# A change to a kernel

A Trainium2 kernel in raw Bass. Each change is traced through the code before it is run; then its result is given, and at the end why.

## The inputs

From the reference program:

~~~python
D_MODEL = 1024
BATCH = 1
SEQ = 256
DEPTH = 1
DEC_BATCH = 1
DEC_SEQ = 512
PAST_LEN = 128
MIX_WIDTH = D_MODEL
HG_HEADS = 4
HG_KEY_DIM = 128
HG_VAL_DIM = (MIX_WIDTH // 2) // HG_HEADS
HG_FWIDTH = HG_HEADS * HG_KEY_DIM
HG_WIDTH = HG_HEADS * HG_VAL_DIM
HG_CHUNK = 64
DA_HEADS = 4
DA_QK_DIM = 64
DA_VAL_DIM = 2 * DA_QK_DIM
DA_QK_WIDTH = DA_HEADS * 2 * DA_QK_DIM
DA_WIDTH = DA_HEADS * DA_VAL_DIM
ROT_DIM = DA_QK_DIM // 4
ROPE_THETA = 500000.0
Q_BLOCK = 128
N_EXPERTS = 16
CAPACITY_FACTOR = 2
D_FF = 2816
NORM_EPS = 1e-6
IN_WIDTHS = (HG_FWIDTH, HG_FWIDTH, HG_FWIDTH, HG_WIDTH, HG_WIDTH, DA_QK_WIDTH, DA_QK_WIDTH, DA_WIDTH)
IN_WIDTH = HG_FWIDTH * 3 + HG_WIDTH * 2 + DA_QK_WIDTH * 2 + DA_WIDTH
kernel_name = "hymba_hgrn2_diffattn_ec_moe_encoder"
_drawn_inputs = setup_inputs
def setup_inputs(seed: int = 0) -> dict:
    key = jax.random.key(seed)
    ks = jax.random.split(key, 20)
    def nrm(k, shape, scale):
        return jax.random.normal(k, shape, jnp.float32) * scale
    def gain(k, shape):
        return 1.0 + 0.02 * jax.random.normal(k, shape, jnp.float32)
    return {
        "x_prompt": nrm(ks[0], (BATCH, SEQ, D_MODEL), 1.0),
        "x_sample": nrm(ks[1], (DEC_BATCH, DEC_SEQ, D_MODEL), 1.0),
        "norm1_w": gain(ks[2], (DEPTH, D_MODEL)),
        "w_in": nrm(ks[3], (DEPTH, D_MODEL, IN_WIDTH), D_MODEL ** -0.5),
        "hg_lb_fwd": nrm(ks[4], (DEPTH + 1, HG_FWIDTH), 0.1),
        "hg_lb_bwd": nrm(ks[5], (DEPTH + 1, HG_FWIDTH), 0.1),
        "hg_norm_w": gain(ks[6], (DEPTH, HG_VAL_DIM)),
        "q_norm_w": gain(ks[7], (DEPTH, DA_QK_DIM)),
        "k_norm_w": gain(ks[8], (DEPTH, DA_QK_DIM)),
        "lambda_q1": nrm(ks[9], (DEPTH, DA_QK_DIM), 0.1),
        "lambda_k1": nrm(ks[10], (DEPTH, DA_QK_DIM), 0.1),
        "lambda_q2": nrm(ks[11], (DEPTH, DA_QK_DIM), 0.1),
        "lambda_k2": nrm(ks[12], (DEPTH, DA_QK_DIM), 0.1),
        "subln_w": gain(ks[13], (DEPTH, DA_VAL_DIM)),
        "w_out": nrm(ks[14], (DEPTH, MIX_WIDTH, D_MODEL), MIX_WIDTH ** -0.5),
        "norm2_w": gain(ks[15], (DEPTH, D_MODEL)),
        "router_w": nrm(ks[16], (DEPTH, D_MODEL, N_EXPERTS), D_MODEL ** -0.5),
        "w1": nrm(ks[17], (DEPTH, N_EXPERTS, D_MODEL, D_FF), D_MODEL ** -0.5),
        "w3": nrm(ks[18], (DEPTH, N_EXPERTS, D_MODEL, D_FF), D_MODEL ** -0.5),
        "w2": nrm(ks[19], (DEPTH, N_EXPERTS, D_FF, D_MODEL), D_FF ** -0.5),
    }
def setup_inputs(seed=0):
    import zlib
    import numpy as np
    out = dict(_drawn_inputs(seed))
    spreads = {}
    factors = {'hg_lb_fwd': 8.0,
     'hg_lb_bwd': 8.0,
     'hg_norm_w': 4.407,
     'q_norm_w': 3.783,
     'k_norm_w': 4.399,
     'lambda_q1': 5.688,
     'lambda_k1': 8.0,
     'subln_w': 3.867,
     'norm2_w': 4.108,
     'lambda_q2': 7.163,
     'lambda_k2': 8.0}
    for name, (base, spread) in spreads.items():
        noise = np.random.default_rng([zlib.crc32(name.encode()), seed]).standard_normal(out[name].shape)
        drawn = base * np.exp(spread * noise) if base else spread * noise
        out[name] = __import__('jax').numpy.asarray(drawn.astype(out[name].dtype))
    for name, factor in factors.items():
        out[name] = (out[name] * factor).astype(out[name].dtype)
    return out
~~~

## The kernel

This version passes the check below. Parts that the changes do not touch are left out, as marked.

~~~python
from contextlib import ExitStack
import numpy as np
import concourse.bass as bass
from concourse import mybir
F32 = mybir.dt.float32
F32R = mybir.dt.float32r
U32 = mybir.dt.uint32
U8 = mybir.dt.uint8
ALU = mybir.AluOpType
ACT = mybir.ActivationFunctionType
AX = mybir.AxisListType
P = 128
D = 1024
KT = D // P
PROMPT, SAMPLE = 256, 512
T = PROMPT + SAMPLE
TILES = T // P
PROMPT_TILES = PROMPT // P
HEADS = 4
HW = HEADS * P
EPS = 1e-6
QK_DIM = 64
LAM_INIT = 0.2
HC = 256
PIECES = 8 * HW // HC
FM_PIECES = 3 * HW // HC
ORDER = [2, 3, 4, 5, 0, 1]
SAMPLE_TILES = 4
FIRST_TILE = [2, 2, 2, 2, 0, 0]
KEY_TILES = [4, 4, 4, 4, 2, 2]
FM_UNITS = 3 * HEADS
TM_UNITS = (PIECES - FM_PIECES) * TILES
COLUMNS = [0, 1, 2, 3, 4, 5, 10, 11, 12, 13, 6, 7, 8, 9, 14, 15]
QK_UNITS = 4 * TILES
QK_HALVES = QK_UNITS // 3
QK_BUFS = 3
HG_PIECES = (6, 7)
LEVELS = [64, 32, 16, 8, 4, 2, 1]
NL = len(LEVELS)
STEPS = 1 + NL
GROUP = 2
PREPS = [(step, g * GROUP + i) for g in range(HEADS // GROUP) for step in range(STEPS + 1) for i in range(GROUP)]
LUS = [u for u in PREPS if u[0] < STEPS]
KEY_BUFS = 3
SPARSE = 8
PREP_AT = [3 * (i + 1) for i in range(SPARSE)] + [26 + i * 34 // 28 for i in range(len(PREPS) - SPARSE)]
LU_AT = [PREP_AT[PREPS.index(u)] for u in LUS]
PRODUCTS = {2: 0, 4: 384, 8: 576, 16: 672, 32: 720, 64: 744}
STAGES = 4
STATE_UNITS = [(0, 0), (1, 1), (0, 2), (1, 5), (0, 3), (1, 4), (0, 4), (1, 3)]
ATT_UNITS = TILES * HEADS
GLA_AT = 2
OUT_AT = 12
# ... lines 54 to 61 stand in the diff
FT = FF // P
CAP_P, CAP_S = 2 * PROMPT // EXPERTS, 2 * SAMPLE // EXPERTS
CAPS = [CAP_S, CAP_P]
WIDTHS = [SAMPLE, PROMPT]
SAMPLE_ROUNDS = CAP_S // 8
ROUNDS_DURING = 4
SLOTS = CAP_P + CAP_S
BLOCK_W = [1024, 1024, 768]
BLOCK_AT = [0, 1024, 2048]
BLOCK_KT = [[3, 3, 2], [3, 3, 2], [4, 4]]
NB = len(BLOCK_W)
UP = [(b, m, sum(BLOCK_KT[b][:i]), n) for b in range(NB) for m in range(2) for i, n in enumerate(BLOCK_KT[b])]
W2_KT = [3, 2, 3, 3, 3, 2, 3, 3]
W2_AT = [sum(W2_KT[:j]) for j in range(len(W2_KT))]
CHUNKS = len(UP) + len(W2_KT)
FIRST = {(b, m): min(c for c, u in enumerate(UP) if u[:2] == (b, m)) for b in range(NB) for m in range(2)}
LAST = {(b, m): max(c for c, u in enumerate(UP) if u[:2] == (b, m)) for b in range(NB) for m in range(2)}
RING = 6
SPLIT = 3
EARLY = 2
CHUNK = 3 * D
HALVES = [[(BLOCK_AT[b] // P + g * BLOCK_W[b] // (2 * P), BLOCK_W[b] // (2 * P)) for g in range(2)] for b in range(NB)]
HID_AT = {LAST[b, 1] + 2 + g: (b, g) for b in range(NB) for g in range(2)}
XE_AT = {len(UP) + 3: 0, len(UP) + 4: 1}
T_PER_EXPERT = 2 * NB + 2
def build(nc, x, norm1, w_in, lbf, lbb, hgw, qw, kw, lams, subw, w_out, norm2, rw, w1, w3, w2,
          ident_d, masks_d, cos_d, sin_d, out, tm_d, qk_d, xt_d):
    perm = ExitStack()
    def sb(stack, name, shape, dt=F32, side="left"):
        return stack.enter_context(nc.sbuf_tensor(name, shape, dt, side=side))
    def sem(name):
        return perm.enter_context(nc.semaphore(name))
    ident = sb(perm, "ident", [P, P])
    norm_w = sb(perm, "head_norm_w", [P, 2, P])
    qk_w = sb(perm, "qk_norm_w", [P, 2, QK_DIM])
    cos = sb(perm, "cos", [P, TILES, 8])
    sin = sb(perm, "sin", [P, TILES, 8])
    lam4 = sb(perm, "lambda_rows", [P, 4, QK_DIM])
    lam_p = sb(perm, "lambda_products", [P, 2, QK_DIM])
    lam_s = sb(perm, "lambda_sums", [P, 2])
    neg_lam = sb(perm, "neg_lambda", [P, 1])
    lb_raw = sb(perm, "lb_raw", [P, 2, 2, HEADS])
    lb_max = sb(perm, "lb_max", [P, 2, HEADS])
    lb = sb(perm, "lb", [P, 2, HEADS])
    one_minus_lb = sb(perm, "one_minus_lb", [P, 2, HEADS])
    token = sb(perm, "token", [SLOTS, EXPERTS], U32)
# ... lines 108 to 117 left out
    exp_sum = sb(perm, "exp_sum", [P, ATT_UNITS, 2])
    exp_r = sb(perm, "exp_r", [P, ATT_UNITS, 2])
    eps_sq = sb(perm, "eps_squares", [P, TILES, HEADS])
    chunk_decay = sb(perm, "chunk_decay", [P, HEADS, 2, TILES])
    left0, right = ExitStack(), ExitStack()
    raw_w = sb(left0, "raw_w", [P, KT, HC])
    qk_raw = [sb(left0, f"qk_raw{i}", [P, 3, HC]) for i in range(QK_BUFS)]
    stage = [sb(left0, f"stage{i}", [P, HC]) for i in range(STAGES)]
    sq = [sb(left0, f"sq{i}", [P, HC]) for i in range(2)]
    first = ExitStack()
    x_in = sb(first, "x_in", [P, TILES, D])
    x_scaled = sb(first, "x_scaled", [P, TILES, D])
    norm1_bc = sb(first, "norm1_bc", [P, D])
    first.close()
    left0.close()
    mixed_stack = ExitStack()
    mixed = sb(mixed_stack, "mixed", [P, TILES, D])
    gla = ExitStack()
    gate = sb(gla, "gate", [P, HEADS, 2, T])
    keys = sb(gla, "keys", [P, HEADS, 2, T])
    q_fm = sb(gla, "q_fm", [P, HEADS, T])
    att_t = sb(gla, "att_t", [P, HEADS, T])
    lev = ExitStack()
    masks = sb(lev, "masks", [P, NL, P], U8)
    rope_t = sb(lev, "rope_t", [P, 4, 3, 4, 8])
    before = ExitStack()
    q_sig = [sb(before, f"q_sigmoid{i}", [P, T]) for i in range(2)]
    masks_f = sb(before, "masks_f", [P, NL, P])
    before.close()
    products = sb(lev, "products", [P, GROUP, 2, T])
    key_mix = [sb(lev, f"key_mix{i}", [P, T]) for i in range(KEY_BUFS)]
    lev.close()
    states = sb(gla, "states", [P, len(STATE_UNITS), HW])
    gla.close()
    xh = sb(right, "x_high", [P, KT, T], F32R, "right")
    xlo = sb(right, "x_low", [P, KT, T], F32R, "right")
    wh, wl = [None, None], [None, None]
    for i in (1, 0):
        wh[i] = sb(right, f"w_high{i}", [P, KT, HC], F32R, "right")
        wl[i] = sb(right, f"w_low{i}", [P, KT, HC], F32R, "right")
    right.close()
    att = ExitStack()
    v_tm = sb(att, "v_tm", [P, TILES, HW], side="right")
    av = sb(att, "av", [P, TILES, HW], side="right")
    probs = [sb(att, f"probs{i}", [P, 2, 512], side="right") for i in range(PROBS)]
# ... lines 163 to 172 stand in the diff
    wol = sb(outp, "wo_low", [P, KT, D], F32R)
# ... lines 174 to 185 stand in the diff
    lmax = sb(outp, "logit_max", [P, TILES])
    lexp = sb(outp, "logit_exp", [P, TILES, EXPERTS])
    lsum = sb(outp, "logit_sum", [P, TILES])
    aff = sb(outp, "affinity", [P, TILES, EXPERTS])
    aff_t = [[sb(outp, f"affinity_t{g}{i}", [EXPERTS, WIDTHS[g]]) for i in range(2)] for g in range(2)]
    top = [sb(outp, f"top_values{g}", [EXPERTS, CAPS[g]]) for g in range(2)]
    top_i = [sb(outp, f"top_tokens{g}", [EXPERTS, CAPS[g]], U32) for g in range(2)]
    slot_gate = sb(outp, "slot_gate", [EXPERTS, SLOTS])
    slot_token = [sb(outp, f"slot_token{g}", [EXPERTS, (CAP_S, SLOTS)[g]]) for g in range(2)]
    outp.close()
    mixed_stack.close()
    moe = ExitStack()
    ring = [sb(moe, f"ring{i}", [P, CHUNK], side="right") for i in range(RING)]
    hid = sb(moe, "hid", [SLOTS, FF])
    hid_h = sb(moe, "hid_high", [P, FT, SLOTS], F32R)
    hid_l = sb(moe, "hid_low", [P, FT, SLOTS], F32R)
    xe = sb(moe, "xe", [SLOTS, D])
    xeh = sb(moe, "xe_high", [P, KT, SLOTS], F32R)
    xel = sb(moe, "xe_low", [P, KT, SLOTS], F32R)
    y_sb = sb(moe, "y_rows", [SLOTS, D])
    ch = [sb(moe, f"chunk_high{i}", [P, CHUNK], F32R) for i in (2, 0, 1)]
    ch = ch[1:] + ch[:1]
    cl = [sb(moe, f"chunk_low{i}", [P, CHUNK], F32R) for i in range(SPLIT)]
    pair = [perm.enter_context(nc.psum_tensor(f"pair{i}", [P, 1024], F32)) for i in range(4)]
    PA, PB, PC, PD = pair
    ident_in = sem("ident_in")
    norm1_in = sem("norm1_in")
    consts_in = sem("consts_in")
    lb_in = sem("lb_in")
    masks_in = sem("masks_in")
    masks_done = sem("masks_done")
    norm2_in = sem("norm2_in")
    x_tile_in = [sem(f"x_tile_in{i}") for i in range(TILES)]
    w_in_sem = [sem(f"w_piece_in{i}") for i in range(2)]
    table_in = sem("table_input")
    x_mean = sem("x_mean_squares")
    setup_v = sem("setup_v")
    setup_a = sem("setup_a")
    x_sq = sem("x_sq")
    x_std = sem("x_std")
    x_rstd = sem("x_rstd")
    xs_ready = sem("xs_ready")
    x_t = sem("x_t")
    xh_done = sem("xh_done")
    xl_done = sem("xl_done")
    wh_done = sem("w_high_done")
    wl_done = sem("w_low_done")
    fm_mm = sem("fm_mm")
    fm_act = sem("fm_act")
    q_done = sem("q_done")
    f_done = sem("f_done")
    k_done = sem("k_done")
    tm_mm = sem("tm_mm")
    tm_ev = sem("tm_ev")
    stage_full = sem("stage_full")
    stage_out = [sem(f"stage_out{i}") for i in range(STAGES)]
    sq_full = sem("sq_full")
    sq_used = sem("sq_used")
    prep_done = sem("level_prepared")
    prod_done = sem("block_products")
    key_mixed = sem("keys_mixed")
# ... lines 247 to 257 stand in the diff
    qk_t = sem("qk_transposed")
    qk_ev = sem("qk_evacuated")
    kd_t = sem("kdec_transposed")
    kd_ev = sem("kdec_evacuated")
    u_mm = sem("update_mm")
    s_done = sem("state_done")
    sc_mm = sem("scores_mm")
    mx_done = sem("score_max")
    ex_done = sem("score_exp")
    pd_v = sem("probs_v")
    pd_rdy = sem("probs_ready")
    pt_mm = sem("probs_transposed")
    pt_ev = sem("probs_t_evacuated")
    pv_mm = sem("pv_mm")
    ao_ev = sem("attention_out")
    go_mm = sem("gla_mm")
    go_ev = sem("gla_out")
    o_sq = sem("out_squares")
    o_red = sem("out_squares_used")
    g_sq = sem("gla_squares")
    g_red = sem("gla_squares_used")
    o_std = sem("out_std")
    o_v = sem("out_v")
    o_eps = sem("out_eps_squares")
    wo_in = [sem(f"wo_in{i}") for i in range(2)]
    woh_done = sem("wo_high_done")
    wol_done = sem("wo_low_done")
    xa_in = [sem(f"x_again_in{i}") for i in range(2)]
    hg_in = [sem(f"hg_in{i}") for i in range(2)]
    mix_v = sem("mix_v")
    mix_rdy = sem("mix_ready")
    mt_mm = sem("mix_transposed")
    mth_done = sem("mix_high_done")
    mtl_done = sem("mix_low_done")
    wo_mm = sem("wo_mm")
    h_done = sem("h_done")
    h_sq = sem("h_squares")
    h_out = [sem(f"h_out{t}") for t in range(TILES)]
    h_mean = sem("h_mean_squares")
    h_std = sem("h_std")
    h_rstd = sem("h_rstd")
    rw_done = sem("router_w_scaled")
    xt_done = sem("xt_done")
    xt_out = sem("xt_out")
    ht_mm = sem("h_transposed")
    ht_a = sem("h_t_first_half_evacuated")
# ... lines 304 to 311 left out
    slots_v = sem("slots_filled")
    slots_t = sem("slots_transposed")
    route_done = sem("route_done")
    raw_in = [sem(f"chunk_in{i}") for i in range(RING)]
    ch_done = sem("chunk_high_done")
    cl_done = sem("chunk_low_done")
    early_low = sem("early_chunk_low_done")
    used = sem("chunks_used")
    silu_done = sem("silu_done")
    hid_done = sem("hid_done")
    t_mm = sem("t_mm")
    th_done = sem("t_high_done")
    tl_done = sem("t_low_done")
    xe_in = sem("xe_in")
    y_ev = sem("y_evacuated")
    y_out = sem("y_scattered")
    y_free = sem("y_rows_free")
    NCONST = 7
    def tile(t):
        return slice(t * P, (t + 1) * P)
    def mixes_to(i):
        return sum(1 for step, _ in LUS[:i + 1] if step > 0)
    def products_to(i):
        step, h = PREPS[i]
        return sum(1 for s, _ in PREPS[:PREPS.index((step - 1, h)) + 1] if 1 <= s < STEPS)
    def across(buf, h, m, t=None):
        at = buf[:, h, 0, :]
        t0, n = (0, T) if t is None else (t * P, P)
        return bass.AP(at.tensor, at.offset + t0, [list(at.ap[0]), [2 * m, n // (2 * m)], [T + m, 2], [1, m]])
    def split_slot_free(hc):
        old = hc - 2
        return (fm_mm, 2 * old + 2) if old < FM_PIECES else (tm_mm, TILES * (old - FM_PIECES + 1))
    def scores_of(a):
        return pair[a % 2]
    KDEC, GLA = PC[:, 0:512], PC[:, 512:1024]
    PV, PT = PD[:, 0:512], PD[:, 512:1024]
    LOGITS = PC[:, 512:512 + EXPERTS]
    def mix_bank():
        return PC[:, :].rearrange("p (k n) -> p k n", k=KT)
    def h_bank(half):
        return PD[:, half * 512:(half + 1) * 512].rearrange("p (k n) -> p k n", k=4)
    def chunk_view(buf, c):
        k, n = (UP[c][3], BLOCK_W[UP[c][0]]) if c < len(UP) else (W2_KT[c - len(UP)], D)
        return buf[:, 0:k * n].rearrange("p (k n) -> p k n", k=k)
    def chunk_size(c):
        return UP[c][3] * BLOCK_W[UP[c][0]] if c < len(UP) else W2_KT[c - len(UP)] * D
# ... lines 358 to 366 stand in the diff
            src = (w1, w3)[m].rearrange("e d n -> (e d) n")[bass.ds(e * D + (ahead * D + k0 * P), n * P),
                                                            BLOCK_AT[b]:BLOCK_AT[b] + BLOCK_W[b]]
        else:
            j = c - len(UP)
            src = w2.rearrange("e f n -> (e f) n")[bass.ds(e * FF + (ahead * FF + W2_AT[j] * P), W2_KT[j] * P), :]
        src = src.rearrange("(k p) n -> p k n", p=P)
        sp.dma_start(chunk_view(ring[c % RING], c), src).then_inc(raw_in[c % RING], 16)
    block = perm.enter_context(nc.Block())
    @block.sync
    def _(sp):
        with nc.allow_non_contiguous_dma(reason="small constants in a transposed layout"):
            for i, t in enumerate(ORDER):
                sp.dma_start(x_in[:, t, :], x[tile(t), :]).then_inc(x_tile_in[t], 16)
                if i == 1:
                    sp.dma_start(ident[:, :], ident_d).then_inc(ident_in, 16)
                    sp.dma_start(norm1_bc[:, :], norm1.partition_broadcast(P)).then_inc(norm1_in, 16)
            load_piece(sp, 0)
            for i, w in enumerate((hgw, subw)):
                sp.dma_start(norm_w[:, i, :], w.partition_broadcast(P)).then_inc(consts_in, 16)
            for i, w in enumerate((qw, kw)):
                sp.dma_start(qk_w[:, i, :], w.partition_broadcast(P)).then_inc(consts_in, 16)
            sp.dma_start(cos[:, :, :], cos_d).then_inc(consts_in, 16)
            sp.dma_start(sin[:, :, :], sin_d).then_inc(consts_in, 16)
            sp.dma_start(lam4[:, :, :], lams.partition_broadcast(P)).then_inc(consts_in, 16)
            for i, d_lb in enumerate((lbf, lbb)):
                for r in range(2):
                    sp.dma_start(lb_raw[:, i, r, :], d_lb[r, :].rearrange("(h k) -> k h", k=P)).then_inc(lb_in, 16)
            sp.wait_ge(x_t, TILES)
            sp.dma_start(masks_f[:, :, :], masks_d).then_inc(masks_in, 16)
            for hc in range(FM_PIECES + 1):
                sp.wait_ge(wl_done, hc + 1)
                load_piece(sp, hc + 1)
            for n in range(TM_UNITS + 9):
                if n < TM_UNITS and n % TILES == 1 and FM_PIECES + 2 + n // TILES < PIECES:
                    sp.wait_ge(wl_done, FM_PIECES + 2 + n // TILES)
                    load_piece(sp, FM_PIECES + 2 + n // TILES)
                if n == TM_UNITS - TILES + 1:
# ... lines 404 to 411 stand in the diff
                    sp.wait_ge(stage_full, m + 1)
                    sp.dma_start(tm_d[tile(n % TILES), c0:c0 + HC], stage[m % STAGES][:, :]).then_inc(stage_out[m % STAGES], 16)
                if n >= 8 and (n - 8) % 3 == 0 and (n - 8) // 3 < QK_HALVES:
                    q = (n - 8) // 3
                    piece, half = divmod(q, 2)
                    rows = qk_d[bass.ds((piece // 2 * HEADS + piece % 2 * 2) * P, 2 * P), half * 3 * P:(half + 1) * 3 * P]
                    sp.wait_ge(qk_ev, q + 1)
                    sp.dma_start(rows.rearrange("(j p) n -> p j n", p=P),
# ... lines 420 to 431 stand in the diff
            for k in range(2):
                sp.dma_start(hg[k][:, :], tm_d[tile(ORDER[k]), HW:2 * HW]).then_inc(hg_in[k], 16)
                sp.dma_start(x_again[k][:, :], x[tile(ORDER[k]), :]).then_inc(xa_in[k], 16)
            for k in range(2, KT):
                sp.wait_ge(wol_done, k - 1)
                sp.dma_start(wo_raw[k % 2][:, :], w_out[tile(k), :]).then_inc(wo_in[k % 2], 16)
            sp.wait_ge(o_red, TILES)
            sp.dma_start(norm2_bc[:, :], norm2.partition_broadcast(P)).then_inc(norm2_in, 16)
            sp.dma_start(rw_sb[:, :, :], rw.rearrange("(k p) e -> p k e", p=P)).then_inc(norm2_in, 16)
            with nc.allow_non_contiguous_dma(reason="one vector in a transposed layout"):
                sp.dma_start(norm2_t[:, :], norm2.rearrange("(k p) -> p k", p=P)).then_inc(norm2_in, 16)
            for t in range(TILES):
                if t >= 1:
                    load_chunk(sp, 0, t - 1)
                if t + 2 < TILES:
                    sp.wait_ge(mix_rdy, t + 1)
                    sp.dma_start(hg[t % 2][:, :], tm_d[tile(ORDER[t + 2]), HW:2 * HW]).then_inc(hg_in[t % 2], 16)
                sp.wait_ge(h_done, t + 1)
                sp.dma_start(out[tile(ORDER[t]), :], mixed[:, t, :]).then_inc(h_out[t], 16)
                if t + 2 < TILES:
                    sp.dma_start(x_again[t % 2][:, :], x[tile(ORDER[t + 2]), :]).then_inc(xa_in[t % 2], 16)
                if t >= 1:
                    sp.wait_ge(xt_done, t)
                    sp.dma_start(xt_d[tile(ORDER[t - 1]), :], mixed[:, t - 1, :]).then_inc(xt_out, 16)
            sp.wait_ge(xt_done, TILES)
            sp.dma_start(xt_d[tile(ORDER[TILES - 1]), :], mixed[:, TILES - 1, :]).then_inc(xt_out, 16)
            for c in range(EARLY):
                sp.wait_ge(early_low, c + 1)
                load_chunk(sp, 0, c + RING)
            sp.wait_ge(route_done, 3)
            load_chunk(sp, 0, RING - 1)
            with sp.Fori(0, EXPERTS - 1) as e:
                for c in range(EARLY, CHUNKS + EARLY):
                    sp.wait_ge(cl_done, e * CHUNKS + (c + 1))
                    load_chunk(sp, e, (c + RING) % CHUNKS, (c + RING) // CHUNKS)
            for c in range(EARLY, CHUNKS - RING):
                sp.wait_ge(cl_done, (EXPERTS - 1) * CHUNKS + c + 1)
                load_chunk(sp, EXPERTS - 1, c + RING)
    @block.tensor
    def _(pe):
        def split_mm(dst, a_high, a_low, b_high, b_low, first, last):
            pe.matmul(dst, a_high, b_high, start=first, stop=False)
            pe.matmul(dst, a_high, b_low, start=False, stop=False)
            return pe.matmul(dst, a_low, b_high, start=False, stop=last)
        pe.wait_ge(ident_in, 16)
        for i, t in enumerate(ORDER):
# ... lines 478 to 480 left out
            for k in range(KT):
                mm = pe.transpose(pair[2 + i % 2][:, tile(k)], x_scaled[:, t, tile(k)], ident[:, :])
            mm.then_inc(x_t, 1)
        for u in range(FM_UNITS):
# ... lines 485 to 492 left out
            dst = pair[u % 2]
            cols = slice((u % 2) * P, (u % 2 + 1) * P)
            for d0, d1, x0, x1, tiles in ((0, SAMPLE, PROMPT, T, SAMPLE_TILES), (512, 512 + PROMPT, 0, PROMPT, TILES)):
                if u == 0:
                    pe.wait_ge(xl_done, tiles)
                for k in range(KT):
                    mm = split_mm(dst[:, d0:d1], wh[hc % 2][:, k, cols], wl[hc % 2][:, k, cols],
                                  xh[:, k, x0:x1], xlo[:, k, x0:x1], k == 0, k == KT - 1)
            mm.then_inc(fm_mm, 1)
        def token_major(n):
# ... lines 503 to 507 left out
            dst = PC[:, (n % 2) * 512:(n % 2) * 512 + HC]
            for k in range(KT):
                mm = split_mm(dst, xh[:, k, tile(t)], xlo[:, k, tile(t)], wh[hc % 2][:, k, :],
                              wl[hc % 2][:, k, :], k == 0, k == KT - 1)
            mm.then_inc(tm_mm, 1)
        def pairs_of_level(i):
            step, h = LUS[i]
            m = 1 << max(step - 1, 0)
            dst = pair[i % 2]
# ... lines 517 to 525 left out
            for t in range(TILES):
                at = dst[:, t // 3 * 512 + t % 3 * P:t // 3 * 512 + t % 3 * P + P]
                query = q_fm[:, h, tile(t)] if step <= 1 else across(gate, h, m, t)
                mm = pe.matmul(at, key_mix[i % KEY_BUFS][:, tile(t)], query, start=True, stop=True)
            mm.then_inc(lu_mm, 1)
        def transpose_qk(q):
# ... lines 532 to 534 left out
            for j in range(2):
                for i in range(3):
                    mm = pe.transpose(PD[:, tile(3 * j + i)], qk_raw[q % QK_BUFS][:, i, tile(j)], ident[:, :])
            mm.then_inc(qk_t, 1)
        for n in range(TM_UNITS + 2):
            if n < TM_UNITS:
                token_major(n)
            if n - 1 in LU_AT:
                pairs_of_level(LU_AT.index(n - 1))
            if n >= 6 and n % 3 == 0 and (n - 6) // 3 < QK_HALVES:
                transpose_qk((n - 6) // 3)
        def transpose_kdec(w):
            d, t = STATE_UNITS[w]
            if w == 0:
                pe.wait_ge(prep_done, len(PREPS))
                pe.wait_ge(tm_ev, TM_UNITS)
            else:
                pe.wait_ge(kd_ev, w)
            for h in range(HEADS):
                mm = pe.transpose(KDEC[:, tile(h)], keys[:, h, d, tile(t)], ident[:, :])
            mm.then_inc(kd_t, 1)
        def updates(w):
            d, t = STATE_UNITS[w]
            pe.wait_ge(kd_ev, w + 1)
            if w == 0:
                pe.wait_ge(v_in, 16)
            else:
                pe.wait_ge(s_done, w)
            for h in range(HEADS):
                mm = pe.matmul(GLA[:, tile(h)], kdec_tm[w % KDEC_BUFS][:, tile(h)], v_tm[:, t, tile(h)], start=True, stop=True)
            mm.then_inc(u_mm, 1)
        def hgrn_out(i):
            t = ORDER[i]
            if i >= 1:
                pe.wait_ge(go_ev, i)
            else:
                pe.wait_ge(s_done, len(STATE_UNITS))
                pe.wait_ge(lu_ev, len(LUS))
            for h in range(HEADS):
                terms = [(att_t[:, h, tile(t)], v_tm[:, t, tile(h)])]
                if (0, t - 1) in STATE_UNITS:
                    terms.append((gate[:, h, 1, tile(t)], states[:, STATE_UNITS.index((0, t - 1)), tile(h)]))
                if (1, t + 1) in STATE_UNITS:
                    terms.append((gate[:, h, 0, tile(t)], states[:, STATE_UNITS.index((1, t + 1)), tile(h)]))
                for j, (a, b) in enumerate(terms):
                    mm = pe.matmul(GLA[:, tile(h)], a, b, start=j == 0, stop=j == len(terms) - 1)
            mm.then_inc(go_mm, 1)
# ... lines 582 to 598 stand in the diff
            if a == 0:
                pe.wait_ge(qk_ev, QK_HALVES)
            else:
                pe.wait_ge(pt_ev, a)
            for k in range(KEY_TILES[a // HEADS]):
                mm = pe.transpose(PT[:, tile(k)], probs[a % PROBS][:, 0, tile(k)], ident[:, :])
            mm.then_inc(pt_mm, 1)
        def values(a):
# ... lines 607 to 613 stand in the diff
                mm = pe.matmul(PV[:, tile(h)], probs_t[a % 2][:, tile(k)],
                               av[:, FIRST_TILE[i] + k, tile(h)], start=k == 0, stop=k == KEY_TILES[i] - 1)
            mm.then_inc(pv_mm, 1)
        for a in range(ATT_UNITS + 3):
            if a < ATT_UNITS:
                scores(a)
            if 0 <= a - GLA_AT < len(STATE_UNITS):
                transpose_kdec(a - GLA_AT)
            if 2 <= a < ATT_UNITS + 2:
                transpose_probs(a - 2)
            if 0 <= a - GLA_AT - 1 < len(STATE_UNITS):
                updates(a - GLA_AT - 1)
            if 0 <= a - OUT_AT < TILES:
                hgrn_out(a - OUT_AT)
            if a >= 3:
                values(a - 3)
        def transpose_mix(t):
            pe.wait_ge(mix_rdy, t + 1)
            if t == 0:
                pe.wait_ge(go_ev, TILES)
            else:
                pe.wait_ge(mtl_done, t)
            if t >= 3:
                pe.wait_ge(lg_ev, t - 2)
            for k in range(KT):
                mm = pe.transpose(PC[:, tile(k)], mixed[:, t, tile(k)], ident[:, :])
            mm.then_inc(mt_mm, 1)
        def transpose_h(t):
            pe.wait_ge(h_done, t + 1)
            if t == 0:
                pe.wait_ge(pt_ev, ATT_UNITS)
                pe.wait_ge(ao_ev, TILES)
            else:
                pe.wait_ge(ht_a, t)
                pe.wait_ge(ht_v, t)
            for k in range(KT):
                mm = pe.transpose(PD[:, tile(k)], mixed[:, t, tile(k)], ident[:, :])
            mm.then_inc(ht_mm, 1)
        def logits(t):
            pe.wait_ge(ht_a, t + 1)
            pe.wait_ge(ht_v, t + 1)
            pe.wait_ge(mtl_done, min(t + 3, TILES))
            if t == 0:
                pe.wait_ge(rw_done, 1)
            else:
                pe.wait_ge(lg_ev, t)
            for k in range(KT):
                mm = pe.matmul(LOGITS, xtt[t % 2][:, k, :], rw_sb[:, k, :], start=k == 0, stop=k == KT - 1)
            mm.then_inc(lg_mm, 1)
        def transpose_affinity(g):
            t0, t1 = GROUPS[g]
# ... lines 665 to 669 left out
            for t in range(t0, t1):
                mm = pe.transpose(PC[0:EXPERTS, tile(t - t0)], aff[:, t, :], ident[:, :])
            mm.then_inc(rt_t, 1)
        transpose_mix(0)
        transpose_mix(1)
        for t in range(TILES):
# ... lines 676 to 682 left out
            for k in range(KT):
# ... lines 684 to 689 left out
                if t == SAMPLE_TILES and k == KT - 1:
                    transpose_affinity(0)
                for half in range(2):
                    cols = slice(half * 512, (half + 1) * 512)
                    mm = split_mm(pair[t % 2][:, cols], mth[t % 2][:, k, :], mtl[t % 2][:, k, :],
                                  woh[:, k, cols], wol[:, k, cols], k == 0, k == KT - 1)
            mm.then_inc(wo_mm, 1)
# ... lines 697 to 706 left out
        TB = (PC[:, 0:512], PC[:, 512:1024])
        def transpose_rows(j, value):
            if j == 0:
                pe.wait_ge(xe_in, value)
            for k in range(4):
                mm = pe.transpose(TB[j][:, k * SLOTS:(k + 1) * SLOTS], xe[:, tile(4 * j + k)],
                                  ident[0:SLOTS, 0:SLOTS])
            mm.then_inc(t_mm, 1)
# ... lines 715 to 717 left out
        def expert(e, last):
            for c in range(CHUNKS):
                pe.wait_ge(cl_done, e * CHUNKS + (c + 1))
                hi, lo = chunk_view(ch[c % SPLIT], c), chunk_view(cl[c % SPLIT], c)
                if c < len(UP):
                    b, m, k0, n = UP[c]
# ... lines 724 to 729 left out
                    for k in range(n):
                        for c0 in range(0, BLOCK_W[b], 512):
                            cols = slice(c0, min(c0 + 512, BLOCK_W[b]))
                            mm = split_mm((PA, PB)[m][0:SLOTS, cols], xeh[:, k0 + k, :], xel[:, k0 + k, :],
                                          hi[:, k, cols], lo[:, k, cols], k0 + k == 0, k0 + k == KT - 1)
                else:
# ... lines 736 to 743 left out
                    for k in range(W2_KT[j]):
                        kk = W2_AT[j] + k
                        for half in range(2):
                            cols = slice(half * 512, (half + 1) * 512)
                            mm = split_mm(PD[0:SLOTS, cols], hid_h[:, kk, :], hid_l[:, kk, :],
                                          hi[:, k, cols], lo[:, k, cols], kk == 0, kk == FT - 1)
                mm.then_inc(used, 1)
                if c in HID_AT:
                    b, g = HID_AT[c]
                    k0, n = HALVES[b][g]
                    pe.wait_ge(hid_done, e * NB + (b + 2))
                    pe.wait_ge(tl_done, e * T_PER_EXPERT + (1 + 2 * b + g))
                    for i in range(n):
                        mm = pe.transpose(TB[g][:, i * SLOTS:(i + 1) * SLOTS], hid[:, tile(k0 + i)],
                                          ident[0:SLOTS, 0:SLOTS])
                    mm.then_inc(t_mm, 1)
# ... lines 760 to 766 left out
    def _(act):
# ... lines 768 to 772 left out
        def squares(i):
            t = ORDER[i]
# ... lines 775 to 779 left out
        def x_high(i):
            act.wait_ge(x_t, i + 1)
            act.activation(xh[:, :, tile(ORDER[i])], pair[2 + i % 2][:, :].rearrange("p (k n) -> p k n", k=KT),
# ... lines 783 to 798 left out
        for u in range(FM_UNITS):
# ... lines 800 to 802 left out
            if u < HEADS:
                if u >= 2:
                    act.wait_ge(q_done, u - 1)
                dst = q_sig[u % 2][:, :]
            else:
                dst = gate[:, u % HEADS, 2 - u // HEADS, :]
            if u == 0:
                act.wait_ge(x_t, TILES)
            act.activation(dst[:, PROMPT:T], pair[u % 2][:, 0:SAMPLE], ACT.Sigmoid)
            act.activation(dst[:, 0:PROMPT], pair[u % 2][:, 512:512 + PROMPT], ACT.Sigmoid).then_inc(fm_act, 1)
# ... lines 813 to 863 left out
        def evac_kdec(w):
            act.wait_ge(kd_t, w + 1)
            if w >= KDEC_BUFS:
                act.wait_ge(u_mm, w - KDEC_BUFS + 1)
            act.activation(kdec_tm[w % KDEC_BUFS][:, :], KDEC, ACT.Copy).then_inc(kd_ev, 1)
# ... lines 869 to 883 left out
        def exponentials(a):
# ... lines 885 to 888 left out
            for c in range(2):
                ins = act.activation(probs[a % PROBS][:, c, 0:n], scores_of(a)[:, c * 512:c * 512 + n], ACT.Exp,
# ... lines 891 to 898 left out
        def w_out_high(k):
            act.wait_ge(wo_in[k % 2], 16 * (k // 2 + 1))
            act.activation(woh[:, k, :], wo_raw[k % 2][:, :], ACT.Copy).then_inc(woh_done, 1)
# ... lines 902 to 941 left out
        def router_exp(g):
            t0, t1 = GROUPS[g]
            act.wait_ge(rt_v, 7 * g + 3)
            act.activation(lexp[:, t0:t1, :], logit[:, t0:t1, :], ACT.Exp).then_inc(rt_exp, 1)
        mix_high(0)
        mix_high(1)
        for t in range(TILES):
# ... lines 949 to 954 left out
            if t == SAMPLE_TILES - 1:
                router_exp(0)
        router_exp(1)
        TB = (PC[:, 0:512], PC[:, 512:1024])
# ... lines 959 to 967 left out
        def expert(e, last):
            for cc in range(2, CHUNKS + 2):
# ... lines 970 to 977 left out
                if c in HID_AT:
                    b, g = HID_AT[c]
                    k0, n = HALVES[b][g]
                    act.wait_ge(t_mm, e * T_PER_EXPERT + (3 + 2 * b + g))
                    act.activation(hid_h[:, k0:k0 + n, :], TB[g][:, 0:n * SLOTS].rearrange("p (k n) -> p k n", k=n),
# ... lines 983 to 1003 left out
    def _(dve):
# ... lines 1005 to 1008 left out
        def mean_and_rstd(g):
            two = slice(2 * g, 2 * g + 2)
            dve.wait_ge(x_sq, 2 * g + 2)
            dve.tensor_scalar(stat1[:, two], stat1[:, two], 1.0 / D, EPS, ALU.mult, ALU.add).then_inc(x_mean, 1)
# ... lines 1013 to 1015 left out
        def scale(i):
            t = ORDER[i]
            dve.scalar_tensor_tensor(out=x_scaled[:, t, :], in0=x_in[:, t, :], scalar=rstd1[:, i:i + 1],
                                     in1=norm1_bc[:, :], op0=ALU.mult, op1=ALU.mult).then_inc(xs_ready, 1)
        def x_low(i):
            dve.wait_ge(xh_done, i + 1)
            dve.tensor_tensor(xlo[:, :, tile(ORDER[i])], pair[2 + i % 2][:, :].rearrange("p (k n) -> p k n", k=KT),
                              xh[:, :, tile(ORDER[i])].bitcast(F32), ALU.subtract).then_inc(xl_done, 1)
# ... lines 1024 to 1066 left out
        for u in range(FM_UNITS):
# ... lines 1068 to 1070 left out
            if u < HEADS:
                for d0, d1, p0 in ((PROMPT, T, 0), (0, PROMPT, 512)):
# ... lines 1073 to 1088 left out
        def block_products(h, d, m):
            v = gate[:, h, d, :] if m == 1 else products[:, h % GROUP, d, PRODUCTS[m]:PRODUCTS[m] + T // m]
            v = v.rearrange("p (b s) -> p b s", s=2)
            return [v[:, :, s:s + 1].to_broadcast([P, T // (2 * m), m]) for s in range(2)]
        def double_products(h, m):
            v = gate[:, h, :, :] if m == 1 else products[:, h % GROUP, :, PRODUCTS[m]:PRODUCTS[m] + T // m]
            v = v.rearrange("p d (b s) -> p d b s", s=2)
            dst = chunk_decay[:, h, :, :] if 2 * m == P else products[:, h % GROUP, :, PRODUCTS[2 * m]:PRODUCTS[2 * m] + T // (2 * m)]
            dve.tensor_tensor(dst, v[:, :, :, 0], v[:, :, :, 1], ALU.mult).then_inc(prod_done, 1)
# ... lines 1098 to 1101 left out
        def widen_queries(h, m):
# ... lines 1103 to 1105 left out
            factor = bass.AP(f.tensor, f.offset + at + 1, [list(f.ap[0]), [2, T // (2 * m)], [T - 1, 2], [0, m]])
            return dve.tensor_tensor(own, own, factor, ALU.mult)
        def prepare(i):
# ... lines 1109 to 1122 left out
            elif step == 2:
# ... lines 1124 to 1129 left out
                ins = dve.tensor_tensor(bass.AP(g.tensor, g.offset, [list(g.ap[0]), [T + 1, 2], [2, T // 2]]),
                                        bass.AP(q.tensor, q.offset, [list(q.ap[0]), [1, 2], [2, T // 2]]),
                                        bass.AP(f.tensor, f.offset + PRODUCTS[2], [list(f.ap[0]), [T, 2], [1, T // 2]]),
# ... lines 1133 to 1140 left out
        def merge(i):
# ... lines 1142 to 1145 left out
            dst = att_t[:, h, :].rearrange("p (g t n) -> p g t n", g=2, n=P)
            src = pair[i % 2][:, :].rearrange("p (g n) -> p g n", g=2)[:, :, 0:384].rearrange("p g (t n) -> p g t n", n=P)
            if step == 0:
                mask = ident[:, :].unsqueeze(1).unsqueeze(1).to_broadcast([P, 2, 3, P])
                ins = dve.tensor_tensor(dst, src, mask, ALU.mult)
            else:
                mask = masks[:, NL - step, :].unsqueeze(1).unsqueeze(1).to_broadcast([P, 2, 3, P])
                ins = dve.copy_predicated(dst, mask, src)
# ... lines 1154 to 1166 left out
        def qk_norm(q):
# ... lines 1168 to 1171 left out
            rows = qk_raw[q % QK_BUFS][:, :, :].rearrange("p t (g n) -> p t g n", n=QK_DIM)
            dve.tensor_tensor(rows, rows, qk_rstd[:, t, g].unsqueeze(3).to_broadcast([P, 3, 4, QK_DIM]), ALU.mult).then_inc(qk_v, 1)
# ... lines 1174 to 1177 left out
            x1, x2 = rows[:, :, :, 0:8], rows[:, :, :, 8:16]
# ... lines 1179 to 1218 left out
        def score_max(a):
            n = KEY_TILES[a // HEADS] * P
            dve.wait_ge(sc_mm, a + 1)
            dve.tensor_reduce(neg_max[:, a, :], scores_of(a)[:, :].rearrange("p (c n) -> p c n", c=2)[:, :, 0:n],
# ... lines 1223 to 1262 left out
        for a in range(ATT_UNITS + 4):
# ... lines 1264 to 1274 left out
            if 0 <= a - WO_AT - 1 < KT:
                k = a - WO_AT - 1
                dve.wait_ge(woh_done, k + 1)
                dve.tensor_tensor(wol[:, k, :], wo_raw[k % 2][:, :], woh[:, k, :].bitcast(F32), ALU.subtract).then_inc(wol_done, 1)
# ... lines 1279 to 1307 left out
        def h_mean_square(t):
            dve.wait_ge(h_sq, t + 1)
            dve.tensor_scalar(stat2[:, t:t + 1], stat2[:, t:t + 1], 1.0 / D, EPS, ALU.mult, ALU.add).then_inc(h_mean, 1)
# ... lines 1311 to 1319 left out
        def router_logits(g):
            t0, t1 = GROUPS[g]
            own = logit[:, t0:t1, :]
            dve.wait_ge(lg_ev, t1)
            dve.tensor_reduce(lmax[:, t0:t1], own, AX.X, ALU.max).then_inc(rt_v, 1)
            dve.wait_ge(rt_v, 7 * g + 1)
            dve.tensor_tensor(own, own, lmax[:, t0:t1].unsqueeze(2).to_broadcast([P, t1 - t0, EXPERTS]),
                              ALU.subtract).then_inc(rt_v, 1)
            dve.wait_ge(rt_v, 7 * g + 2)
            dve.wait_ge(h_rstd, t1)
            dve.tensor_tensor(own, own, rstd2[:, t0:t1].unsqueeze(2).to_broadcast([P, t1 - t0, EXPERTS]),
                              ALU.mult).then_inc(rt_v, 1)
        def router_affinity(g):
            t0, t1 = GROUPS[g]
            dve.wait_ge(rt_exp, g + 1)
            dve.tensor_reduce(lsum[:, t0:t1], lexp[:, t0:t1, :], AX.X, ALU.add).then_inc(rt_v, 1)
            dve.wait_ge(rt_v, 7 * g + 4)
            dve.reciprocal(lsum[:, t0:t1], lsum[:, t0:t1]).then_inc(rt_v, 1)
            dve.wait_ge(rt_v, 7 * g + 5)
            dve.tensor_tensor(aff[:, t0:t1, :], lexp[:, t0:t1, :],
                              lsum[:, t0:t1].unsqueeze(2).to_broadcast([P, t1 - t0, EXPERTS]), ALU.mult).then_inc(rt_ready, 1)
            dve.sem_inc(rt_v, 2)
        def affinity_columns(g):
            dve.wait_ge(rt_t, g + 1)
            dve.tensor_copy(aff_t[g][0][:, :], PC[0:EXPERTS, 0:WIDTHS[g]]).then_inc(top_v[g], 1)
# ... lines 1345 to 1357 left out
        for t in range(SAMPLE_TILES - 1):
# ... lines 1359 to 1366 left out
        t = SAMPLE_TILES - 1
# ... lines 1368 to 1408 left out
        dve.tensor_scalar(slot_token[0][:, :], top_i[0][:, :], float(PROMPT), None, ALU.add).then_inc(slots_v, 1)
# ... lines 1410 to 1414 left out
        TB = (PC[:, 0:512], PC[:, 512:1024])
# ... lines 1416 to 1424 left out
        def expert(e, last):
            for cc in range(2, CHUNKS + 2):
# ... lines 1427 to 1435 left out
                if c in HID_AT:
                    b, g = HID_AT[c]
                    k0, n = HALVES[b][g]
                    dve.wait_ge(th_done, e * T_PER_EXPERT + (3 + 2 * b + g))
                    dve.tensor_tensor(hid_l[:, k0:k0 + n, :], TB[g][:, 0:n * SLOTS].rearrange("p (k n) -> p k n", k=n),
                                      hid_h[:, k0:k0 + n, :].bitcast(F32), ALU.subtract).then_inc(tl_done, 1)
# ... lines 1442 to 1452 left out
    def _(pool):
        def gather(e):
            pool.indirect_dma_start(out=xe[:, :], out_offset=None, in_=xt_d,
                                    in_offset=bass.IndirectOffsetOnAxis(ap=token[:, e:e + 1], axis=0),
                                    bounds_check=T - 1).then_inc(xe_in, 16)
# ... lines 1458 to 1465 left out
        for e in range(EXPERTS):
# ... lines 1467 to 1470 left out
            pool.indirect_dma_start(out=out, out_offset=bass.IndirectOffsetOnAxis(ap=token[:, e:e + 1], axis=0),
                                    in_=y_sb[:, :], in_offset=None, bounds_check=T - 1,
# ... lines 1473 to 1475 left out
    moe.close()
    perm.close()
def constants():
# ... lines 1479 to 1485 left out
    position = np.concatenate([np.arange(PROMPT), np.arange(SAMPLE)]).astype(np.float32)
    angle = (position[:, None] * inv_freq[None, :]).reshape(TILES, P, half).transpose(1, 0, 2)
    return ident, masks, np.ascontiguousarray(np.cos(angle)), np.ascontiguousarray(np.sin(angle))
def kernel(**inputs):
# ... lines 1490 to 1508 left out
    out = nc.dram_tensor("y", (T, D), F32, kind="ExternalOutput").ap()
    tm_d = nc.dram_tensor("projected", (T, 5 * HW), F32).ap()
    qk_d = nc.dram_tensor("queries_and_keys", (2 * HEADS * P, T), F32).ap()
    xt_d = nc.dram_tensor("moe_rows", (T, D), F32).ap()
    build(nc, *aps, out, tm_d, qk_d, xt_d)
    y = run_bass_kernel_spmd(nc, [arrays], core_ids=[0]).results[0]["y"]
    return y[None, :PROMPT], y[None, PROMPT:]
~~~

## The check

Each version is built for the chip and then run in the instruction-level simulator with its race detector on. The run must end, and the outputs must be finite and agree with the reference within bounds. A version can fail by a data race, a semaphore race, a deadlock, NaN or inf, wrong values, a read of memory that it has not written, or a refusal by the build. The simulator fills memory that was never written with NaN and refuses most reads of bytes that still belong to an earlier tile. The race detector takes semaphore waits and drains, with what follows from them, as order. Queue order serves between TensorE's matmuls and transposes, except in the row-tile case below; on another engine it does not order a compute instruction's write after an earlier compute instruction's read, whatever the distance. It also counts as data races, when nothing orders them, two engines on one PSUM bank and 32-partition quadrant, reads included; two matmuls from different row tiles of one tiling mode into one bank and quadrant; and two Pool instructions in which different Q7 cores both read or both write the same 16 partitions, the cores being counted from each operand's start partition. A wait on an engine's compute instruction covers its earlier compute instructions. Most reads of SBUF or PSUM bytes last written under another tensor's name are refused, padding included.

## Change 1, to the kernel above

~~~diff
--- before.py
+++ after.py
@@ -54,8 +54,7 @@
 WO_AT = OUT_AT + TILES + 1
 NORM_AT = ATT_UNITS
 PROBS = 3
-KDEC_BUFS = 4
-EARLY_HEADS = 2
+KDEC_BUFS = 6
 EXPERTS = 16
 GROUPS = [(0, SAMPLE_TILES), (SAMPLE_TILES, TILES)]
 FF = 2816
@@ -163,10 +162,9 @@
     probs_t = [sb(att, f"probs_t{i}", [P, 512], side="right") for i in range(2)]
     kdec_tm = [sb(att, f"kdec_tm{i}", [P, HW], side="right") for i in range(KDEC_BUFS)]
     sq_o = sb(att, "sq_o", [P, D], side="right")
-    qt, kt_ = [None] * HEADS, [None] * HEADS
-    for h in (2, 3, 0, 1):
-        qt[h] = sb(att, f"q_t{h}", [P, T], side="right")
-        kt_[h] = sb(att, f"k_t{h}", [P, T], side="right")
+    qk_t_of = {(g, m, h): sb(att, f"{'qk'[m]}_t{g}{h}", [P, WIDTHS[g]], side="right")
+               for g in (1, 0) for m in range(2) for h in range(HEADS)}
+    qt, kt_ = [[[qk_t_of[g, m, h] for h in range(HEADS)] for g in range(2)] for m in range(2)]
     att.close()
     outp = ExitStack()
     woh = sb(outp, "wo_high", [P, KT, D], F32R)
@@ -174,12 +172,12 @@
     hg = [sb(outp, f"hg{i}", [P, HW]) for i in range(2)]
     x_again = [sb(outp, f"x_again{i}", [P, D]) for i in range(2)]
     mth = [sb(outp, f"mix_high{i}", [P, KT, P], F32R) for i in range(2)]
+    raw_out = ExitStack()
+    wo_raw = [sb(raw_out, f"wo_raw{i}", [P, D]) for i in range(2)]
+    raw_out.close()
     mtl = [sb(outp, f"mix_low{i}", [P, KT, P], F32R) for i in range(2)]
     norm2_t = sb(outp, "norm2_t", [P, KT])
     rw_sb = sb(outp, "router_w", [P, KT, EXPERTS])
-    raw_out = ExitStack()
-    wo_raw = [sb(raw_out, f"wo_raw{i}", [P, D]) for i in range(2)]
-    raw_out.close()
     xtt = [sb(outp, f"h_t{i}", [P, KT, P]) for i in range(2)]
     norm2_bc = sb(outp, "norm2_bc", [P, D])
     logit = sb(outp, "logit", [P, TILES, EXPERTS])
@@ -247,11 +245,11 @@
     lu_mm = sem("level_mm")
     lu_ev = sem("level_merged")
     v_in = sem("v_in")
-    av_in = sem("av_in")
+    av_in = [sem(f"av_in{g}") for g in range(2)]
     qk_full = sem("qk_unit_copied")
     qk_ms = sem("qk_mean_squares")
     qk_out = [sem(f"qk_out{i}") for i in range(QK_BUFS)]
-    qkt_in = [sem(f"qkt_in{h}") for h in range(HEADS)]
+    qkt_in = [sem(f"qkt_in{g}") for g in range(2)]
     qk_std = sem("qk_std")
     qk_v = sem("qk_v")
     qk_rdy = sem("qk_ready")
@@ -358,9 +356,14 @@
     def load_piece(sp, hc):
         c0 = COLUMNS[hc] * HC
         sp.dma_start(raw_w[:, :, :], w_in[:, c0:c0 + HC].rearrange("(k p) n -> p k n", p=P)).then_inc(w_in_sem[hc % 2], 16)
-    def load_head(sp, h):
-        sp.dma_start(kt_[h][:, :], qk_d[(HEADS + h) * P:(HEADS + h + 1) * P, :]).then_inc(qkt_in[h], 16)
-        sp.dma_start(qt[h][:, :], qk_d[h * P:(h + 1) * P, :]).then_inc(qkt_in[h], 16)
+    def load_heads(sp, g):
+        c0 = (PROMPT, 0)[g]
+        for h in range(HEADS):
+            for dst, row in ((kt_[g][h], HEADS + h), (qt[g][h], h)):
+                sp.dma_start(dst[:, :], qk_d[row * P:(row + 1) * P, c0:c0 + WIDTHS[g]]).then_inc(qkt_in[g], 16)
+    def load_values(sp, g):
+        t0, t1 = ((2, TILES), (0, 2))[g]
+        sp.dma_start(av[:, t0:t1, :], tm_d[t0 * P:t1 * P, 4 * HW:5 * HW].rearrange("(t p) n -> p t n", p=P)).then_inc(av_in[g], 16)
     def load_chunk(sp, e, c, ahead=0):
         if c < len(UP):
             b, m, k0, n = UP[c]
@@ -404,8 +407,7 @@
                     sp.wait_ge(tm_mm, TM_UNITS - TILES)
                     for i in range(QK_BUFS):
                         sp.wait_ge(qk_out[i], 16 * len(range(i, QK_HALVES, QK_BUFS)))
-                    for h in range(EARLY_HEADS):
-                        load_head(sp, h)
+                    load_heads(sp, 0)
                 if QK_UNITS <= n < TM_UNITS:
                     m = n - QK_UNITS
                     c0 = (COLUMNS[FM_PIECES + n // TILES] - FM_PIECES) * HC
@@ -420,12 +422,12 @@
                                  qk_raw[q % QK_BUFS][:, :, :].rearrange("p t n -> p (t n)").rearrange("p (j n) -> p j n", j=2)
                                  ).then_inc(qk_out[q % QK_BUFS], 16)
             sp.wait_ge(tm_mm, TM_UNITS)
+            sp.dma_start(v_tm[:, :, :], tm_d[:, 0:HW].rearrange("(t p) n -> p t n", p=P)).then_inc(v_in, 16)
             for i in range(STAGES):
                 sp.wait_ge(stage_out[i], 16 * ((TM_UNITS - QK_UNITS) // STAGES))
-            sp.dma_start(v_tm[:, :, :], tm_d[:, 0:HW].rearrange("(t p) n -> p t n", p=P)).then_inc(v_in, 16)
-            for h in range(EARLY_HEADS, HEADS):
-                load_head(sp, h)
-            sp.dma_start(av[:, :, :], tm_d[:, 4 * HW:5 * HW].rearrange("(t p) n -> p t n", p=P)).then_inc(av_in, 16)
+            load_values(sp, 0)
+            load_heads(sp, 1)
+            load_values(sp, 1)
             sp.wait_ge(go_mm, TILES)
             for k in range(2):
                 sp.dma_start(wo_raw[k % 2][:, :], w_out[tile(k), :]).then_inc(wo_in[k % 2], 16)
@@ -582,17 +584,17 @@
         def scores(a):
             i, h = divmod(a, HEADS)
             n = KEY_TILES[i] * P
-            k0 = FIRST_TILE[i] * P
+            g = 0 if i < SAMPLE_TILES else 1
             if a < 2:
                 pe.wait_ge(lu_ev, len(LUS))
             else:
                 pe.wait_ge(ex_done, a - 1)
-            if a < HEADS:
-                pe.wait_ge(qkt_in[h], 32)
+            if a == GROUPS[g][0] * HEADS:
+                pe.wait_ge(qkt_in[g], 32 * HEADS)
             for c in range(2):
                 rows = slice(c * QK_DIM, (c + 1) * QK_DIM)
-                mm = pe.matmul(scores_of(a)[:, c * 512:c * 512 + n], qt[h][rows, tile(ORDER[i])],
-                               kt_[h][rows, k0:k0 + n], start=True, stop=True)
+                mm = pe.matmul(scores_of(a)[:, c * 512:c * 512 + n], qt[g][h][rows, tile(ORDER[i] - FIRST_TILE[i])],
+                               kt_[g][h][rows, 0:n], start=True, stop=True)
             mm.then_inc(sc_mm, 1)
         def transpose_probs(a):
             pe.wait_ge(pd_rdy, a + 1)
@@ -607,7 +609,9 @@
             i, h = divmod(a, HEADS)
             pe.wait_ge(pt_ev, a + 1)
             if a == 0:
-                pe.wait_ge(av_in, 16)
+                pe.wait_ge(av_in[0], 16)
+            if a == SAMPLE_TILES * HEADS:
+                pe.wait_ge(av_in[1], 16)
             if h == 0 and i >= 1:
                 pe.wait_ge(ao_ev, i)
             for k in range(KEY_TILES[i]):
~~~

### Trace

**Step 1, inventory.**
- Constants: `KDEC_BUFS` goes 4 to 6; `EARLY_HEADS` goes.
- `att` stack: `qt`, `kt_` become 16 buffers, indexed group then head, 2048 B wide for g=0 and 1024 B for g=1; `sq_o` shifts.
- `outp` stack: `wo_raw` moves before `mtl`, so it aliases `mtl`.
- Semaphores: `av_in` becomes two, `qkt_in` goes from four to two.
- `load_head` becomes `load_heads` (8 DMAs per group); `load_values` is new.
- sp stream: group 0 heads load at n=55; `v_tm` loads before the `stage_out` waits; then values 0, heads 1, values 1.
- PE: `scores` uses group buffers and waits at a=0 and a=16; `values` waits at a=0 and a=16.

**Step 2, right-side addresses.** Offsets are from the right end. Old owners: `xh` 0–24576, `xlo` –49152, `wh1` –57344, `wl1` –65536, `wh0` –73728, `wl0` –81920. New owners: `v_tm` 0–12288, `av` –24576, `probs` –36864, `probs_t` –40960, six `kdec_tm` –53248, `sq_o` –57344, g=1 heads 8×1024 –65536, g=0 heads 8×2048 –81920. The extent equals the old stack's 81920 exactly, so the right stack reaches no deeper than before.

**Step 3, early group 0 loads.** Can they hit live weights? They cover `wh0` and `wl0`. `sp.wait_ge(tm_mm, TM_UNITS - TILES)` is tm_mm ≥ 54, units 0..53. Piece 14 (even parity) is units 48..53; units 54..59 use piece 15 in `wh1`/`wl1`. No piece 16 exists, so nothing writes slot 0 again. The DRAM side waits `qk_out` at 48, 48, 32, all eight halves. Both sides are ordered.

**Step 4, head shapes and counts.** For g=0, c0=256 and width 512, giving columns 256..767; for g=1, c0=0 and width 256. At a=0, ORDER 2 minus FIRST_TILE 2 is tile 0, keys 0:512. At a=12 (i=3), 5-2=3, the last query tile. At a=16, g=1, tile 0, keys 0:256; a=20 gives tile 1. Every slice fits its buffer and selects the same tokens as before. Eight DMAs give 128, equal to `32 * HEADS`, so the wait takes the full sum. `GROUPS[1][0] * HEADS` is 16, and later units follow it in PE order. Both components still start at partitions 0 and 64 and write separate banks.

**Step 5, `v_tm` before the `stage_out` waits.** Are the rows in DRAM yet? Columns 0:512 come from COLUMNS entries 6 and 7, units n=24..35, m=0..11. The sp stream has passed `sp.wait_ge(stage_full, m + 1)` with m=35. Filling stage 3 for m=35 must follow the output of m=31 from that buffer, and m=32, 33, 34 must follow 28, 29, 30. The fill code is left out, but each of the four buffers is used nine times, and such a fill without its `stage_out` wait would itself be a race in the passing version. Through it, m=0..11 completed long before. The four outputs still possibly in flight, m=32..35, belong to columns 2304 up, disjoint from the read. The SBUF destination lies on `xh`, whose last reads are covered by tm_mm ≥ 60.

**Step 6, what else `v_in` used to cover.** Previously `v_in` also implied that all stages were out. The `stage` buffers lie at 17408–21504 of the area that `mixed` reuses. Could HGRN output land on a stage still being read? `hgrn_out(0)` runs at a=12, while `values(0)` at a=3 has already waited `av_in[0]`. That DMA is issued only after every `stage_out` reaches 144. Attention output depends on `values` too. The lost implication is thus supplied by another wait earlier in the PE stream. `states` writes after `updates` go to gla memory, not this area.

**Step 7, value halves.** Group 0 loads tiles 2..5 from rows 256..767; group 1 loads tiles 0..1. Reads use `FIRST_TILE[i] + k`: 2..5 for a<16, 0..1 from a=16, where `av_in[1]` is awaited. Columns 2048:2560 are complete after the `stage_out` waits. sp never waits for attention before issuing them, so no cycle arises. Queue order is not relied on: each load has its own semaphore.

**Step 8, six kdec buffers.** Slots 4 and 5 sit on `wh1`'s first half. `evac_kdec(4)` waits `kd_t` ≥ 5, a PE transpose after all token-major matmuls, so `wh1` is dead. At w=6, `u_mm` ≥ 1 covers the update that read slot 0; w=7 waits 2. `transpose_kdec` still waits `kd_ev` for the bank. `sq_o` sits on `wh1`'s second half, and it is used for output squares, well after those matmuls.

**Step 9, `wo_raw` at its new place.** Offsets from the end of `mixed`: `woh` –32768, `wol` –65536, `hg` –69632, `x_again` –77824, `mth` –86016, then `wo_raw` and `mtl` both 86016–94208. `states` occupies 73728–90112, so `wo_raw[0]` covers state slots 6 and 7. Its load waits `go_mm` ≥ 6, after the last state read. The other half covers `products` and `key_mix`, dead because PE waited `prep_done` and all of `lu_ev`. `norm2_t` keeps its place at 94208. Against group 0 heads, `wo_raw` moved down 8736 B while the heads' lowest byte moved down 4096, so no new meeting. `norm2_bc` and later buffers load or fill after `o_red` ≥ 6, when scores are over.

**Step 10, `wo_raw` against `mtl`.** DVE reads `wo_raw[0]` for k=6 at a=26 and `wo_raw[1]` for k=7 at a=27 (WO_AT=19). `mtl` is later written, and DVE queue order does not count for a write after a read. Is there a waited chain? A low-part write must follow its transpose, whose PE code waits `pe.wait_ge(mix_rdy, t + 1)`. If DVE raises `mix_rdy` after its a loop, that wait covers the `wol` reads and the chain DVE, PE, ACT, DVE closes it. The last attention outputs end around a=27, and the mixing needs norms that begin at NORM_AT=24. The deciding placement is in left-out lines; for a tile mixed before a=26 or 27 the `mix_rdy` wait alone would not cover the read, and the WAR would rest on another wait. ACT's own reads precede `woh_done`, which DVE waited.

**Step 11, weighing.** No printed line shows a fault. The riskiest new access is the `mtl` write over `wo_raw`, closed by `pe.wait_ge(mix_rdy, t + 1)` provided mixing follows the loop. Second is `v_tm`'s earlier load, closed by the `stage_full` wait at m=35. The forecast is a pass; if it fails, a data race on `mtl` comes first.

Verdict before the run: it passes the check (chance of passing: 82 in 100).

### Result

The version passed the check. It also gave the right result on a Trainium2 chip.

## Why change 1 passed

A near version failed with a data race:

~~~text
RaceCondition: Single-core race (core 0)
WRITE(q_t00) without proper synchronization with prior op READ(w_low1) which is PE instruction #2180, but this WRITE is only synchronized with PE instructions through #2166. The current op is SDMA packets on HWDGE queue of SP (qSPDynamicHW) engines 0,1,2,3,4,5,6,7,8,9,10,11,12,13,14,15 (#76 on engine 0).
Prior Instruction I-2888 :  PE Matmult out=[dt.float32@pair2_set+512:[[1024, 128], [1, 256]]] in=[dt.float32r@w_low1_set+512:[[2048, 128], [1, 256]], dt.float32r@x_high_set+1664:[[6144, 128], [1, 128]]] start_tensor_calc=False stop_tensor_calc=False tile_size=(128, 128) tile_position=(0, 0) 
[cut]
~~~

From that version to this one:

~~~diff
--- before.py
+++ after.py
@@ -163,6 +163,7 @@
     kdec_tm = [sb(att, f"kdec_tm{i}", [P, HW], side="right") for i in range(KDEC_BUFS)]
     sq_o = sb(att, "sq_o", [P, D], side="right")
-    qt = [[sb(att, f"q_t{g}{h}", [P, WIDTHS[g]], side="right") for h in range(HEADS)] for g in (1, 0)][::-1]
-    kt_ = [[sb(att, f"k_t{g}{h}", [P, WIDTHS[g]], side="right") for h in range(HEADS)] for g in (1, 0)][::-1]
+    qk_t_of = {(g, m, h): sb(att, f"{'qk'[m]}_t{g}{h}", [P, WIDTHS[g]], side="right")
+               for g in (1, 0) for m in range(2) for h in range(HEADS)}
+    qt, kt_ = [[[qk_t_of[g, m, h] for h in range(HEADS)] for g in range(2)] for m in range(2)]
     att.close()
     outp = ExitStack()
@@ -589,6 +590,6 @@
             else:
                 pe.wait_ge(ex_done, a - 1)
-            if i == GROUPS[g][0]:
-                pe.wait_ge(qkt_in[g], 32 * (h + 1))
+            if a == GROUPS[g][0] * HEADS:
+                pe.wait_ge(qkt_in[g], 32 * HEADS)
             for c in range(2):
                 rows = slice(c * QK_DIM, (c + 1) * QK_DIM)
~~~

The place most easily broken is `load_heads(sp, 0)`, issued at n=55 under `sp.wait_ge(tm_mm, TM_UNITS - TILES)`. That wait covers token-major units 0..53 only. Units 54..59 still read piece 15 from `wh[1]` and `wl[1]`, which lie 49152 to 65536 bytes from the right end.

The comprehension `for g in (1, 0) for m in range(2) for h in range(HEADS)` makes group the outer order. All eight group 1 buffers fill 57344–65536, exactly on `wl[1]`. All eight group 0 buffers fill 65536–81920, on slot 0, whose last readers are units 48..53. Group 1 loads come after `sp.wait_ge(tm_mm, TM_UNITS)`.

The near version put all `qt` before all `kt_`: `q_t1*` took 57344–61440 and `q_t00` took 61440–63488, inside `w_low1`. Its message names that pair: WRITE(q_t00) by an SP DMA against PE instruction #2180 reading `w_low1`, with order only through #2166.

The rule comes from the code and the message: a DMA write must be ordered after the last matmul reading the bytes it takes. A wait for six units fewer serves only memory that those six units do not read. The chip run of the passing version gave the right result; the near version on a chip was not run.

The trace in hindsight. The forecast was right. Steps 2 and 3 decided it: the byte map put group 0 heads on `wh0` and `wl0`, and tm_mm ≥ 54 covers their last readers. Recounted, both hold.

Step 9 is false in "The other half covers `products` and `key_mix`". From the end of `mixed`, `products` spans 76160–88448 and `key_mix` starts at 88448. The other half, 90112–94208, meets only `key_mix`; it is `wo_raw[0]`, 86016–90112, that meets `products`.

Step 5 rested on the left-out stage fill and step 10 on left-out mixing lines. The simulator pass settles for the checker that neither the early `v_tm` load nor the `mtl` write over `wo_raw` races.

To carry over. When a DMA is issued before the last matmuls finish and its destinations reuse weight buffers, lay out every destination in allocation order in bytes, and check that each one falls only on a buffer whose last reader the wait covers.
